# A change to a kernel

A Trainium2 kernel in raw Bass for eight cores. Each change is traced through the code before it is run; then its result is given, and at the end why.

## The inputs

From the reference program:

~~~python
D_MODEL = 2048
BATCH = 2
SEQ = 4096
DEPTH = 1
GLA_HEADS = 4
GLA_DK = D_MODEL // (2 * GLA_HEADS)
GLA_DV = D_MODEL // GLA_HEADS
GLA_RANK = 16
GLA_TAU = 16.0
GLA_CHUNK = 64
FOX_HEADS = 8
FOX_DH = 128
FOX_BLOCK = 128
D_FF = 5632
CONV_W = 3
PLE_DIM = 256
LN_EPS = 1e-5
RMS_EPS = 1e-6
ALPHA = (2 * DEPTH) ** 0.25
BETA = (8 * DEPTH) ** -0.25
GLA_QK = GLA_HEADS * GLA_DK
GLA_V = GLA_HEADS * GLA_DV
FOX_W = FOX_HEADS * FOX_DH
SPLITS = (GLA_QK, GLA_QK, GLA_V, GLA_V, GLA_RANK,
          FOX_W, FOX_W, FOX_W, FOX_HEADS,
          D_MODEL, D_MODEL)
N_IN = sum(SPLITS)
def setup_inputs(seed: int = 0) -> dict:
    key = jax.random.key(seed)
    ks = jax.random.split(key, 24)
    f32 = jnp.float32
    def nrm(k, shape, scale):
        return jax.random.normal(k, shape, f32) * scale
    L = DEPTH
    return {
        "x": nrm(ks[0], (BATCH, SEQ, D_MODEL), 1.0),
        "p": nrm(ks[1], (DEPTH, BATCH, SEQ, PLE_DIM), 1.0),
        "w_in": nrm(ks[2], (L, D_MODEL, N_IN), D_MODEL ** -0.5),
        "w_gla_lr": nrm(ks[3], (L, GLA_RANK, GLA_QK), GLA_RANK ** -0.5),
        "b_gla_lr": nrm(ks[4], (L, GLA_QK), 0.1),
        "gla_norm_g": 1.0 + nrm(ks[5], (L, GLA_DV), 0.02),
        "b_forget": jax.random.uniform(ks[6], (L, FOX_HEADS), f32, 1.0, 5.0),
        "w_branch_gla": nrm(ks[7], (L, GLA_V, D_MODEL), GLA_V ** -0.5),
        "w_branch_fox": nrm(ks[8], (L, FOX_W, D_MODEL), FOX_W ** -0.5),
        "w_out": nrm(ks[9], (L, D_MODEL, D_MODEL), BETA * D_MODEL ** -0.5),
        "ln1_g": 1.0 + nrm(ks[10], (L, D_MODEL), 0.02),
        "ln1_b": nrm(ks[11], (L, D_MODEL), 0.02),
        "w_gate": nrm(ks[12], (L, D_MODEL, D_FF), D_MODEL ** -0.5),
        "w_up": nrm(ks[13], (L, D_MODEL, D_FF), D_MODEL ** -0.5),
        "conv_w": nrm(ks[14], (L, CONV_W, D_FF), CONV_W ** -0.5),
        "conv_b": nrm(ks[15], (L, D_FF), 0.02),
        "w_down": nrm(ks[16], (L, D_FF, D_MODEL), BETA * D_FF ** -0.5),
        "ln2_g": 1.0 + nrm(ks[17], (L, D_MODEL), 0.02),
        "ln2_b": nrm(ks[18], (L, D_MODEL), 0.02),
        "w_ple_gate": nrm(ks[19], (L, D_MODEL, D_MODEL), D_MODEL ** -0.5),
        "w_ple_proj": nrm(ks[20], (L, PLE_DIM, D_MODEL), BETA * PLE_DIM ** -0.5),
    }
~~~

## The kernel

This version passes the check below. Parts that the changes do not touch are left out, as marked.

~~~python
import numpy as np
import concourse.bass as bass
import concourse.mybir as mybir
from concourse.bass_utils import run_bass_kernel_spmd
F32 = mybir.dt.float32
BF16 = mybir.dt.bfloat16
AF = mybir.ActivationFunctionType
ALU = mybir.AluOpType
D = 2048
S_LEN = 4096
NWIN = 4098
NOWN = 1026
HALO = 2
NREAL = 1024
OWN0 = NWIN - NOWN
NPRE = OWN0 // 128
QB = 114
NQ = NOWN // QB
NBLK = NPRE + NQ
# ... lines 20 to 24 left out
SCL = 128.0 ** -0.5
# ... lines 26 to 30 left out
def blk(b):
    return (b * 128, 128) if b < NPRE else (OWN0 + (b - NPRE) * QB, QB)
# ... lines 33 to 45 left out
    def up(self, name, *key, by=1):
        s = self.get(name)
        self.now[name] += by
        self.value[name, key] = self.now[name]
        return s, by
    def on(self, name, *key):
        return self.get(name), self.counted.get((name, key), 1)
# ... lines 53 to 58 left out
class Ring:
    def __init__(self, banks):
        self.banks, self.n, self.freed = banks, 0, {}
    def take(self):
        bank = self.banks[self.n % len(self.banks)]
        self.n += 1
        return bank, self.freed.pop(bank, None)
    def freed_by(self, bank, *signal):
        self.freed[bank] = signal
def emit(nc, F):
    def din(name, shape, dt=F32):
        return nc.dram_tensor(name, list(shape), dt, kind="ExternalInput").ap()
# ... lines 71 to 104 left out
    yT = nc.dram_tensor("yT", [D, NREAL], F32, kind="ExternalOutput").ap()
# ... lines 106 to 112 left out
    def sb(shape, dt, at=None):
        n = 1
        for s_ in shape[1:]:
            n *= s_
        nbytes = n * (2 if dt == BF16 else 4)
        off = (top[0] if at is None else at) + 31
        off = off // 32 * 32
        assert off + nbytes <= NA_BYTES, (off, nbytes)
        top[0] = off + nbytes
        v = arena[0:shape[0], off // 4:(off + nbytes) // 4]
        if dt == BF16:
            v = v.bitcast(BF16)
        if len(shape) == 3:
            v = v.rearrange("p (a b) -> p a b", a=shape[1])
# ... lines 127 to 133 stand in the diff
    trib = sb([128, 128], BF16)
    ones = sb([128, 128], F32)
    reset_own = sb([128, NOWN], F32)
    kmask = sb([128, NBLK], F32)
# ... lines 138 to 144 left out
    ln1g, ln1b, ln2g, ln2b = (sb([128, DC], F32) for _ in range(4))
# ... lines 146 to 149 left out
    ones33 = sb([128, NBLK], F32)
    assert top[0] <= 12288
    C0, C1, CEPS_LN, CEPS_RMS = (cst[:, i:i + 1] for i in range(4))
    OFF_XT = 12288
    OFF_OFT = OFF_XT + 32832
    OFF_OGT = OFF_OFT + 16416
    OFF_LOCAL = OFF_OGT + 32832
    XT = sb([128, DC, NOWN], BF16, at=OFF_XT)
    OFT = sb([128, 8, NOWN], BF16, at=OFF_OFT)
# ... lines 159 to 161 left out
    KT = sb([128, 4, NWIN], BF16, at=OFF_OGT)
    VA = sb([128, NBLK, 4, 130], BF16)
    QT = sb([128, 4, NOWN], BF16)
    LF = sb([128, NBLK, 8], F32)
    CK = sb([128, NBLK, 8], F32)
# ... lines 167 to 177 stand in the diff
    KH = sb([128, NPRE, 1024], BF16, at=OFF_LOCAL)
    XK = [sb([128, NPRE, 256], BF16) for _ in range(2)] + [sb([128, NPRE, 256], BF16, at=OFF_OGT + 12288 * k) for k in range(2)]
    OFF_MT = NA_BYTES - DC * 1024 * 2
    MT = sb([128, DC, 1024], BF16, at=OFF_MT)
    GLRP = [sb([32, 512], BF16, at=OFF_MT), sb([32, 512], BF16)]
    LP = [sb([128, 512], F32) for _ in range(2)]
    KHF = [sb([128, 512], BF16) for _ in range(2)]
    CP = [sb([128, 513], F32) for _ in range(8)]
# ... lines 186 to 219 left out
    SACC = [sb([128, 342], F32) for _ in range(2)]
    QACC = [sb([128, 342], F32) for _ in range(2)]
    SQ1 = [sb([128, 342], F32) for _ in range(2)]
# ... lines 223 to 232 left out
    WP4 = [sb([128, 2816], BF16) for _ in range(4)]
    SACC2 = sb([128, NREAL], F32)
    QACC2 = sb([128, NREAL], F32)
    SQ2 = [sb([128, 512], F32) for _ in range(2)]
# ... lines 237 to 239 left out
    YO = [sb([128, 512], F32) for _ in range(4)]
    SGT = [sb([128, 512], F32) for _ in range(2)]
    WPP = sb([128, DC, 256], BF16, at=OFF_GE)
# ... lines 243 to 260 stand in the diff
    gla_panels, panel_end = [], {}
    for h in range(4):
        for what in ("k", "q", "v0", "v1", "r0", "r1"):
            gla_panels.append((what, h))
# ... lines 265 to 269 left out
    for grp in range(2):
# ... lines 271 to 287 left out
    def pe_program(pe):
        ring = Ring([0, 1, 2, 3, 4])
        acc = Ring([5, 6])
        def project(key, frees, out_cols, free, w, act, kc, ready=lambda dc: None):
            bank, busy = ring.take()
# ... lines 293 to 299 left out
            ring.freed_by(bank, *frees)
        barrier(pe, "pe", 0)
        for hp in range(2):
            for ti, (t0, n) in enumerate(FOX_TILES):
                X = XTF[ti % 2]
                def x_ready(dc):
                    if dc % 4 == 0:
# ... lines 307 to 312 stand in the diff
                if ti == 0:
                    pe.wait_ge(*F.on("wv_in", hp))
                for tb, b in enumerate(tile_blks(t0, n)):
                    r0, rows = blk(b)[0] - t0, blk(b)[1]
                    project(("v", hp, ti, tb), ("out_v_dve" if tb % 2 else "out_v_act", hp, ti, tb), rows, 512, lambda dc: X[:, dc, r0:r0 + rows],
                            lambda dc: WPF[1][:, dc, :], DC)
                if hp == 0:
                    for tb, b in enumerate(tile_blks(t0, n)):
                        r0, rows = blk(b)[0] - t0, blk(b)[1]
                        if ti == 0 and tb == 0:
                            pe.wait_ge(*F.on("wff_in"))
                        project(("ff", hp, ti, tb), ("out_ff", ti, tb), rows, 8, lambda dc: X[:, dc, r0:r0 + rows],
                                lambda dc: WFF[:, dc, :], DC)
                if t0 >= OWN0:
                    if t0 == OWN0:
# ... lines 328 to 331 left out
            if hp == 0:
                LFf = LF.rearrange("p b h -> p (b h)")
                pe.wait_ge(*F.on("lf", NBLK - 1))
                for k, m in enumerate((tri, ones)):
                    bank, busy = ring.take()
# ... lines 337 to 339 left out
                    pe.matmul(ps[bank][:, 0:NBLK * 8], lhsT=m, rhs=LFf, start=True, stop=True).then_inc(*F.up("grp", "cum", k))
                    ring.freed_by(bank, "out_cum", k)
            pe.wait_ge(*F.on("out_k_act", hp, 8, 2))
            pe.wait_ge(*F.on("out_k_dve", hp, 8, 3))
            pe.wait_ge(*F.on("out_v_act", hp, 8, 2))
            pe.wait_ge(*F.on("out_v_dve", hp, 8, 1))
# ... lines 346 to 391 stand in the diff
        for ai, (a, n) in enumerate(ttiles(NOWN)):
            project(("glr", ai), ("out_glr", ai), 16, n, lambda dc: WG16[:, dc, :], lambda dc: XT[:, dc, a:a + n], DC,
                    (lambda dc: pe.wait_ge(*F.on("xt_in%d" % (dc // 4)))) if ai == 0 else lambda dc: None)
        for h in range(4):
            for kc in range(2):
                col = h * 256 + kc * 128
                for ai, (a, n) in enumerate(ttiles(NOWN)):
                    bank, busy = ring.take()
# ... lines 400 to 406 left out
                    ring.freed_by(bank, "out_z", h, kc, ai)
# ... lines 408 to 415 left out
                for tb in range(NQ):
                    bank, busy = ring.take()
# ... lines 418 to 441 left out
            for tb in range(NQ):
# ... lines 443 to 454 left out
                po, busy = acc.take()
# ... lines 456 to 509 left out
        for grp in range(2):
# ... lines 511 to 542 left out
    def pe_prefix(pe):
        small, big, turned = Ring([0, 1]), Ring([2, 3, 4, 5]), Ring([6, 7])
        pe.wait_ge(*F.on("wg16_in"))
        lag = 3
# ... lines 547 to 590 left out
        ring = Ring(list(range(8)))
# ... lines 592 to 606 left out
    def pe_sums(pe, ring, which, ai, sums, squares, q_by):
        for what, src, by in (("s", sums, "ln_dve"), ("q", squares, q_by)):
# ... lines 609 to 612 left out
            pe.wait_ge(*F.on(by, what + "acc", which, ai, DC - 1))
            n = 342 if which == 1 else 512
            pe.matmul(ps[bank][:, 0:n], lhsT=ones, rhs=src, start=True, stop=True).then_inc(*F.up("grp", "ln", which, what, ai))
            ring.freed_by(bank, "ln_dve", "mu" if what == "s" else "var", which, ai)
    def act_program(act):
        barrier(act, "act", 0)
        for hp in range(2):
            for ti, (t0, n) in enumerate(FOX_TILES):
                for h in (0, 2):
                    act.wait_ge(*F.on("grp", "k", hp, ti, h))
                    act.copy(out=KT[:, h, t0:t0 + n], in_=ps[bank_of["k", hp, ti, h]][:, 0:n]).then_inc(*F.up("out_k_act", hp, ti, h))
                for tb, b in list(enumerate(tile_blks(t0, n)))[::2]:
                    rows = blk(b)[1]
                    act.wait_ge(*F.on("grp", "v", hp, ti, tb))
                    act.copy(out=VA[0:rows, b, :, 0:128],
                             in_=ps[bank_of["v", hp, ti, tb]][0:rows, 0:512].rearrange("p (h d) -> p h d", h=4)).then_inc(
                                 *F.up("out_v_act", hp, ti, tb))
                if hp == 0:
                    for tb, b in enumerate(tile_blks(t0, n)):
                        rows = blk(b)[1]
                        act.wait_ge(*F.on("out_ff", ti, tb))
                        act.wait_ge(*F.on("lf0"))
                        act.activation(out=t8[0:rows], in_=t8[0:rows], func=AF.Exp, scale=-1.0, bias=C0[0:rows]).then_inc(*F.up("t8e", ti, tb))
                        act.wait_ge(*F.on("t8e", ti, tb))
                        act.activation(out=LF[0:rows, b, :], in_=t8[0:rows], func=AF.Ln, scale=1.0, bias=C1[0:rows]).then_inc(*F.up("lf", b))
                if t0 >= OWN0:
                    for h in (0, 2):
# ... lines 640 to 662 stand in the diff
            act.wait_ge(*F.on("grp", "glr", ai))
            if ai == 0:
                act.wait_ge(*F.on("glr0"))
            act.copy(out=GLR[0:16, a:a + n], in_=ps[bank_of["glr", ai]][0:16, 0:n]).then_inc(*F.up("out_glr", ai))
        B3 = Bb.rearrange("p (b t) -> p b t", t=QB)
        for h in range(4):
            for kc in range(2):
                for ai, (a, n) in enumerate(ttiles(NOWN)):
# ... lines 671 to 673 left out
                    act.activation(out=Lb[:, a:a + n], in_=ps[bank_of["z", h, kc, ai]][:, 0:n], func=AF.Exp, scale=-1.0,
                                   bias=nblr[:, h * 2 + kc:h * 2 + kc + 1]).then_inc(*F.up("out_z", h, kc, ai))
                act.wait_ge(*F.on("out_z", h, kc, 2))
                act.activation(out=Lb, in_=Lb, func=AF.Ln, scale=1.0, bias=C1).then_inc(*F.up("lsp", h, kc))
                act.wait_ge(*F.on("dcum", h, kc))
                act.activation(out=Db, in_=Db, func=AF.Exp, scale=1.0 / 16, bias=C0).then_inc(*F.up("dexp", h, kc))
                if kc == 0 and h:
                    act.wait_ge(*F.on("state", h - 1, NQ - 2, 1))
                act.activation(out=EBL[:, kc, 0:NQ], in_=B3[:, :, QB - 1], func=AF.Exp, scale=-1.0 / 16, bias=C0).then_inc(*F.up("ebl", h, kc))
                act.activation(out=EN, in_=Bb, func=AF.Exp, scale=1.0 / 16, bias=C0).then_inc(*F.up("en", h, kc))
                act.activation(out=EP, in_=Bb, func=AF.Exp, scale=-1.0 / 16, bias=C0).then_inc(*F.up("ep", h, kc))
                for tb in range(1, NQ, 2):
                    act.wait_ge(*F.on("grp", "kt", h, kc, tb))
                    act.copy(out=KHt[0:QB, tb, kc * 128:(kc + 1) * 128], in_=ps[bank_of["kt", h, kc, tb]][0:QB, 0:64].bitcast(BF16)).then_inc(
                        *F.up("out_kt_act", h, kc, tb))
            for half in range(2):
                for tb in range(1, NQ, 2):
                    act.wait_ge(*F.on("grp", "gv", h, half, tb))
                    act.copy(out=Vh[0:QB, tb, half * 256:(half + 1) * 256], in_=ps[bank_of["gv", h, half, tb]][0:QB, 0:256]).then_inc(
# ... lines 693 to 695 left out
            for vc in range(4):
                for ai, (a, n) in enumerate(ttiles(NOWN)):
                    act.wait_ge(*F.on("grp", "gr", h, vc, ai))
                    act.activation(out=SG[:, vc, a:a + n], in_=ps[bank_of["gr", h, vc, ai]][:, 0:n], func=AF.Silu, scale=1.0,
                                   bias=C0).then_inc(*F.up("out_gr", h, vc, ai))
# ... lines 701 to 704 left out
            for tb in range(NQ):
                act.wait_ge(*F.on("go", h, tb))
                for vc in range(4):
# ... lines 708 to 713 left out
                    act.activation(out=SQ, in_=ps[bank_of["go", h, tb]][:, vc * QB:(vc + 1) * QB], func=AF.Square, scale=1.0,
                                   bias=C0).then_inc(*F.up("gsq", h, tb, vc))
# ... lines 716 to 726 left out
        for dch in range(DC):
            for ai, (a, n) in enumerate(ttiles(NOWN)):
                prev = (dch, ai - 1) if ai else (dch - 1, 2)
# ... lines 730 to 756 left out
        for grp in range(2):
# ... lines 758 to 780 left out
        for k, (dch, ai) in enumerate(ple_order):
# ... lines 782 to 787 left out
            act.activation(out=R2[:, dch, ai * 512:ai * 512 + 512], in_=R2[:, dch, ai * 512:ai * 512 + 512], func=AF.Identity,
                           scale=ln2g[:, dch:dch + 1], bias=ln2b[:, dch:dch + 1]).then_inc(*F.up("ln_act", "x2f", k))
# ... lines 790 to 795 left out
    def act_prefix(act):
        for i in range(len(steps) + 1):
            if i < len(steps):
# ... lines 799 to 809 left out
                act.activation(out=LP[i % 2], in_=LP[i % 2], func=AF.Ln, scale=1.0, bias=C1).then_inc(*F.up("pre_act", "plsp", i))
            if i >= 1:
                k = i - 1
                act.wait_ge(*F.on("pre_dve", "pcum", k))
                act.activation(out=LP[k % 2], in_=CP[steps[k][1]][:, 0:512], func=AF.Exp, scale=-1.0 / 16, bias=C0).then_inc(*F.up("pre_act", "pdec", k))
        for xc in range(NXC):
            for k in (1, 3):
                act.wait_ge(*F.on("pre_pe", "pm", xc, k))
                act.copy(out=MT[:, xc * 2 + k // 2, 512:1024], in_=ps[bank_of["m", xc, k]]).then_inc(*F.up("pre_act", "mt_act", xc, k))
    def act_rstd(act, which, ai, RS):
        act.wait_ge(*F.on("ln_dve", "var", which, ai))
        act.activation(out=RS, in_=RS, func=AF.Ln, scale=1.0, bias=CEPS_LN).then_inc(*F.up("ln_act", "lnvar", which, ai))
        act.wait_ge(*F.on("ln_act", "lnvar", which, ai))
        act.activation(out=RS, in_=RS, func=AF.Exp, scale=-0.5, bias=C0).then_inc(*F.up("ln_act", "rstd", which, ai))
    def act_affine1(act, ai, dch):
        a, n = ttiles(NOWN)[ai]
        act.wait_ge(*F.on("ln_dve", "xn", 1, ai, dch))
        act.activation(out=X1b[:, dch, a:a + n], in_=R1[:, dch, a:a + n], func=AF.Identity, scale=ln1g[:, dch:dch + 1],
                       bias=ln1b[:, dch:dch + 1]).then_inc(*F.up("ln_act", "x1", ai, dch))
    def act_affine2(act, ai, dch):
        act.wait_ge(*F.on("ln_dve", "xn", 2, ai, dch))
        act.activation(out=X2b[:, dch, HALO + ai * 512:HALO + ai * 512 + 512], in_=R2[:, dch, ai * 512:ai * 512 + 512], func=AF.Identity,
                       scale=ln2g[:, dch:dch + 1], bias=ln2b[:, dch:dch + 1]).then_inc(*F.up("ln_act", "x2", ai, dch))
    def dve_program(dve):
# ... lines 834 to 836 left out
        for i, v in enumerate((0.0, 1.0, 1e-5, 1e-6)):
            dve.memset(cst[:, i:i + 1], v)
        dve.wait_ge(*F.on("consts_sp"))
# ... lines 840 to 847 stand in the diff
                    dve.wait_ge(*F.on("grp", "k", hp, ti, h))
                    dve.tensor_copy(out=KT[:, h, t0:t0 + n], in_=ps[bank_of["k", hp, ti, h]][:, 0:n]).then_inc(*F.up("out_k_dve", hp, ti, h))
                for tb, b in list(enumerate(tile_blks(t0, n)))[1::2]:
                    rows = blk(b)[1]
                    dve.wait_ge(*F.on("grp", "v", hp, ti, tb))
                    dve.tensor_copy(out=VA[0:rows, b, :, 0:128],
                                    in_=ps[bank_of["v", hp, ti, tb]][0:rows, 0:512].rearrange("p (h d) -> p h d", h=4)).then_inc(
                                        *F.up("out_v_dve", hp, ti, tb))
                if hp == 0:
                    for tb, b in enumerate(tile_blks(t0, n)):
                        rows = blk(b)[1]
# ... lines 859 to 861 left out
                        dve.tensor_tensor(out=t8[0:rows], in0=ps[bank_of["ff", hp, ti, tb]][0:rows, 0:8], in1=bfor[0:rows], op=ALU.add).then_inc(
                            *F.up("out_ff", ti, tb))
                if t0 >= OWN0:
                    for h in (1, 3):
                        dve.wait_ge(*F.on("grp", "q", hp, ti, h))
                        dve.tensor_copy(out=QT[:, h, t0 - OWN0:t0 - OWN0 + n], in_=ps[bank_of["q", hp, ti, h]][:, 0:n]).then_inc(
                            *F.up("out_q_dve", hp, ti, h))
            if hp == 0:
                dve.wait_ge(*F.on("grp", "cum", 1))
                dve.tensor_copy(out=TOT.rearrange("p b h -> p (b h)"), in_=ps[bank_of["cum", 1]][:, 0:NBLK * 8]).then_inc(*F.up("out_cum", 1))
                dve.wait_ge(*F.on("out_cum", 1))
                for h in range(8):
                    m = dve.tensor_tensor_scan(out=INC[:, :, h], data0=ones33, data1=TOT[:, :, h], initial=0.0, op0=ALU.mult, op1=ALU.add)
                m.then_inc(*F.up("inc"))
                dve.wait_ge(*F.on("inc"))
                dve.tensor_tensor(out=CK, in0=INC, in1=TOT, op=ALU.subtract).then_inc(*F.up("ck", 0))
                dve.wait_ge(*F.on("ck", 0))
                dve.tensor_tensor(out=CK.rearrange("p b h -> p (b h)"), in0=CK.rearrange("p b h -> p (b h)"),
                                  in1=ps[bank_of["cum", 0]][:, 0:NBLK * 8], op=ALU.add).then_inc(*F.up("out_cum", 0))
# ... lines 881 to 929 stand in the diff
        B3 = Bb.rearrange("p (b t) -> p b t", t=QB)
        for h in range(4):
            for kc in range(2):
# ... lines 933 to 935 left out
                dve.tensor_tensor_scan(out=Bb, data0=reset_own, data1=Lb, initial=0.0, op0=ALU.mult, op1=ALU.add).then_inc(*F.up("bcum", h, kc))
                dve.wait_ge(*F.on("bcum", h, kc))
                dve.tensor_tensor(out=Db.rearrange("p (b t) -> p b t", t=QB), in0=B3, in1=B3[:, :, QB - 1:QB].broadcast_to([128, NQ, QB]),
                                  op=ALU.subtract).then_inc(*F.up("dcum", h, kc))
                for ai, (a, n) in enumerate(ttiles(NOWN)):
                    dve.wait_ge(*F.on("grp", "gk", h, kc, ai))
                    dve.wait_ge(*F.on("dexp", h, kc))
                    if ai == 0 and h:
                        dve.wait_ge(*F.on("grp", "kt", h - 1, kc, NQ - 1))
                    pk = ps[bank_of["gk", h, kc, ai]]
                    dve.tensor_tensor(out=KHT[:, kc, a:a + n], in0=pk[:, 0:n], in1=Db[:, a:a + n], op=ALU.mult).then_inc(*F.up("khat", h, kc, ai))
                    dve.wait_ge(*F.on("en", h, kc))
                    if ai == 0 and kc == 0 and h:
                        dve.wait_ge(*F.on("go", h - 1, NQ - 1))
                    dve.tensor_tensor(out=KNT[:, kc, a:a + n], in0=pk[:, 0:n], in1=EN[:, a:a + n], op=ALU.mult).then_inc(*F.up("knot", h, kc, ai))
                    dve.wait_ge(*F.on("grp", "gq", h, kc, ai))
                    dve.wait_ge(*F.on("ep", h, kc))
                    dve.scalar_tensor_tensor(out=QPT[:, kc, a:a + n], in0=ps[bank_of["gq", h, kc, ai]][:, 0:n], scalar=256.0 ** -0.5,
                                             in1=EP[:, a:a + n], op0=ALU.mult, op1=ALU.mult).then_inc(*F.up("qhat", h, kc, ai))
                for tb in range(0, NQ, 2):
# ... lines 956 to 969 left out
            for tb in range(NQ):
# ... lines 971 to 977 left out
                po = ps[bank_of["go", h, tb]]
# ... lines 979 to 1045 left out
        for grp in range(2):
# ... lines 1047 to 1076 left out
                    dve.tensor_tensor(out=HB[:, fl, a:a + n], in0=ps[bank_of["up", grp, fl, ai]][:, 0:n], in1=GE[:, a:a + n], op=ALU.mult).then_inc(
                        *F.up("out_up", grp, fl, ai))
# ... lines 1079 to 1121 left out
    def dve_prefix(dve):
# ... lines 1123 to 1126 left out
        for i in range(len(steps) + 4):
            if i < len(steps):
# ... lines 1129 to 1137 left out
                dve.tensor_tensor_scan(out=CP[c][:, 1:513], data0=C1.broadcast_to([128, 512]), data1=LP[i % 2], initial=CP[c][:, 0:1],
                                       op0=ALU.mult, op1=ALU.add).then_inc(*F.up("pre_dve", "pcum", i))
            if 1 <= i <= len(steps):
# ... lines 1141 to 1145 left out
                dve.tensor_tensor(out=KHF[k % 2], in0=ps[bank_of["pk", k]], in1=LP[k % 2], op=ALU.mult).then_inc(*F.up("pre_dve", "khf", k))
# ... lines 1147 to 1150 left out
                dve.tensor_copy(out=KH[:, t * 4:t * 4 + 4, c * 128:c * 128 + 128],
                                in_=ps[bank_of["pt", k]][:, 0:256].bitcast(BF16).rearrange("p (b f) -> p b f", b=4)).then_inc(*F.up("pre_dve", "kh", k))
        for xc in range(NXC):
# ... lines 1154 to 1159 stand in the diff
            dve.wait_ge(*F.on("ln_dve", "xn", which, ai - 1, DC - 1))
        dve.tensor_scalar(out=MU[:, 0:n], in0=ps[bank_of["ln", which, "s", ai]][:, 0:n], scalar1=1.0 / D, scalar2=None, op0=ALU.mult).then_inc(
            *F.up("ln_dve", "mu", which, ai))
        dve.wait_ge(*F.on("ln_dve", "mu", which, ai))
        dve.tensor_tensor(out=RS[:, 0:n], in0=MU[:, 0:n], in1=MU[:, 0:n], op=ALU.mult).then_inc(*F.up("ln_dve", "mu2", which, ai))
        dve.wait_ge(*F.on("ln_dve", "mu2", which, ai))
        dve.wait_ge(*F.on("grp", "ln", which, "q", ai))
        dve.scalar_tensor_tensor(out=RS[:, 0:n], in0=ps[bank_of["ln", which, "q", ai]][:, 0:n], scalar=1.0 / D, in1=RS[:, 0:n],
                                 op0=ALU.mult, op1=ALU.subtract).then_inc(*F.up("ln_dve", "var", which, ai))
        dve.wait_ge(*F.on("ln_act", "rstd", which, ai))
    def dve_apply(dve, which, ai, dch, r, MU, RS):
        n = 342 if which == 1 else 512
        dve.wait_ge(*F.on("ln_act", "sq", which, ai, dch))
        dve.tensor_tensor(out=r, in0=r, in1=MU[:, 0:n], op=ALU.subtract).then_inc(*F.up("ln_dve", "xd", which, ai, dch))
        dve.wait_ge(*F.on("ln_dve", "xd", which, ai, dch))
        dve.tensor_tensor(out=r, in0=r, in1=RS[:, 0:n], op=ALU.mult).then_inc(*F.up("ln_dve", "xn", which, ai, dch))
    def pool_program(pool):
        pool.dma_start(out=ident[:], in_=ident_d).then_inc(*F.up("consts_pool", 0, by=16))
        pool.dma_start(out=trib[:], in_=tri_d).then_inc(*F.up("consts_pool", 1, by=16))
# ... lines 1179 to 1183 left out
        for hp in range(2):
# ... lines 1185 to 1292 left out
def kernel(x, p, w_in, w_gla_lr, b_gla_lr, gla_norm_g, b_forget, w_branch_gla, w_branch_fox, w_out,
# ... lines 1294 to 1334 left out
    for c in range(8):
# ... lines 1336 to 1343 left out
        for i in range(NBLK):
            t0, n = blk(i)
# ... lines 1346 to 1348 left out
        back = xw[:OWN0][::-1]
# ... lines 1350 to 1363 left out
~~~

## The check

Each version is built for the chip and then run in the instruction-level simulator with its race detector on. The run must end, and the outputs must be finite and agree with the reference within bounds. A version can fail by a data race, a semaphore race, a deadlock, NaN or inf, wrong values, a read of memory that it has not written, or a refusal by the build. The simulator fills memory that was never written with NaN and refuses most reads of bytes that still belong to an earlier tile.

## Change 1, to the kernel above

~~~diff
--- before.py
+++ after.py
@@ -127,7 +127,9 @@
         elif len(shape) == 4:
             v = v.rearrange("p (a b c) -> p a b c", a=shape[1], b=shape[2])
         return v
-    ps = [nc.alloc_psum_tensor("ps%d" % i, [128, 512], F32)[:, :] for i in range(8)]
+    psum = nc.alloc_psum_tensor("psum", [128, 8 * 512], F32)[:, :]
+    ps = [psum[:, 512 * i:512 * i + 512] for i in range(8)]
+    pairs = [psum[:, 1024 * i:1024 * i + 1024].rearrange("p (a n) -> p a n", a=2) for i in range(2)]
     bank_of = {}
     ident = sb([128, 128], BF16)
     tri = sb([128, 128], F32)
@@ -167,11 +169,15 @@
     TOT = sb([128, NBLK, 8], F32)
     INC = sb([128, NBLK, 8], F32)
     WFF = sb([128, DC, 8], BF16)
-    BI = [sb([128, NBLK], F32) for _ in range(2)]
-    PT4 = [sb([128, 512], BF16) for _ in range(3)]
-    TMP = [sb([128, 512], F32) for _ in range(2)]
-    ON = [sb([128, 128], BF16) for _ in range(2)]
-    sm = sb([128, 8], F32)
+    EB = TOT[:, 0:NPRE, :]
+    FQ = sb([128, NQ, 8], F32)
+    BI = [sb([128, NQ, NQ], F32) for _ in range(2)]
+    PP = [sb([128, 2, 342], BF16) for _ in range(3)]
+    PO = [sb([128, 1026], BF16) for _ in range(2)]
+    TMP = [sb([128, 1026], F32) for _ in range(2)]
+    OP = sb([128, 3, 130], F32)
+    RD = sb([128, 4], F32)
+    ON = [sb([128, 3, 128], BF16) for _ in range(2)]
     t8 = sb([128, 8], F32)
     WPF = [sb([128, DC, 512], BF16) for _ in range(3)]
     WGK = sb([128, DC, 1024], BF16, at=OFF_OGT)
@@ -243,18 +249,28 @@
     X2b = X1b
     items = []
     for h in range(4):
-        for i in range(NQ):
-            qb = NPRE + i
-            js = list(range(0, qb + 1, 4))
-            for gi, j0 in enumerate(js):
-                items.append((h, i, qb, j0, min(4, qb + 1 - j0), gi == 0, gi == len(js) - 1))
+        for t in range(3):
+            own = [("own", h, t, 3 * g) for g in range(t + 1)]
+            pre = [("pre", h, t, 2 * g) for g in range(NPRE // 2)]
+            items += pre[:4] + own + pre[4:]
     n_it = len(items)
+    nth, first_it, last_it = [], {}, {}
+    for it, (kind, h, t, b) in enumerate(items):
+        nth.append(sum(1 for x in items[:it] if x[0] == kind))
+        first_it.setdefault((kind, h, t), it)
+        last_it[kind, h, t] = it
+    pre_its = [it for it in range(n_it) if items[it][0] == "pre"]
+    own_its = [it for it in range(n_it) if items[it][0] == "own"]
+    n_pre, n_own = len(pre_its), len(own_its)
+    tail = {last_it["pre", h, t]: (h, t) for h in range(4) for t in range(3)}
+    def own_cols(t, j):
+        if j < 3 * t:
+            return (j % 3) * 342, 0
+        return (0, 342, 570)[j - 3 * t], j - 3 * t
     x_used = {}
     for hp in range(2):
         for ti, (t0, n) in enumerate(FOX_TILES):
             x_used[hp, ti] = ("q", hp, ti, 3) if t0 >= OWN0 else ("v" if hp else "ff", hp, ti, len(tile_blks(t0, n)) - 1)
-    ends = [(hp, kk) for hp in range(2) for kk in range(n_it) if items[kk][6]]
-    on_before = {e: ends[i - 2] if i >= 2 else None for i, e in enumerate(ends)}
     steps = [(t, c) for t in range(NRT) for c in range(8)]
     gla_heads = [(h, kc) for h in range(4) for kc in range(2)]
     before = dict(zip(gla_heads[1:], gla_heads))
@@ -307,6 +323,9 @@
                         pe.wait_ge(*F.on("x_in%d%d" % (ti % 2, dc // 4), hp, ti))
                 if ti == 0:
                     pe.wait_ge(*F.on("wk_in", hp))
+                    if hp:
+                        pe.wait_ge(*F.on("att_dve", "oft", 0, 11))
+                        ring.freed.clear()
                 for h in range(4):
                     project(("k", hp, ti, h), ("out_k_dve" if h % 2 else "out_k_act", hp, ti, h), 128, n, lambda dc: WPF[0][:, dc, h * 128:h * 128 + 128],
                             lambda dc: X[:, dc, 0:n], DC, x_ready if h == 0 else lambda dc: None)
@@ -346,46 +365,71 @@
             pe.wait_ge(*F.on("out_q_act", hp, 8, 2))
             pe.wait_ge(*F.on("out_q_dve", hp, 8, 3))
             if hp == 0:
-                pe.wait_ge(*F.on("va1"))
+                pe.wait_ge(*F.on("out_cum", 0))
+            slots = Ring([0, 1])
             for kk in range(n_it + 2):
                 if kk < n_it:
-                    h, i, qb, j0, nj, first, last = items[kk]
-                    bank, busy = ring.take()
-                    bank_of["s", hp, kk] = bank
-                    if busy:
-                        pe.wait_ge(*F.on(*busy))
-                    for jj in range(nj):
-                        t0, rows = blk(j0 + jj)
-                        m = pe.matmul(ps[bank][0:rows, jj * QB:(jj + 1) * QB], lhsT=KT[:, h, t0:t0 + rows],
-                                      rhs=QT[:, h, i * QB:(i + 1) * QB], start=True, stop=True)
-                    m.then_inc(*F.up("grp", "s", hp, kk))
-                    ring.freed_by(bank, "out_s", hp, kk)
+                    kind, h, t, b = items[kk]
+                    if kind == "pre":
+                        slot, busy = slots.take()
+                        bank_of["s", hp, kk] = slot
+                        if busy:
+                            pe.wait_ge(*F.on(*busy))
+                        for k in range(2):
+                            m = pe.matmul(pairs[slot][:, k, 0:342], lhsT=KT[:, h, (b + k) * 128:(b + k + 1) * 128],
+                                          rhs=QT[:, h, t * 342:t * 342 + 342], start=True, stop=True)
+                        m.then_inc(*F.up("grp", "s", hp, kk))
+                        slots.freed_by(slot, "att_act", "pre", hp, kk)
+                    else:
+                        for j in range(b, b + 3):
+                            slot, busy = slots.take()
+                            bank_of["so", hp, kk, j] = slot
+                            if busy:
+                                pe.wait_ge(*F.on(*busy))
+                            q0 = t * 342 + own_cols(t, j)[1] * QB
+                            pe.matmul(pairs[slot][0:QB, 0, 0:t * 342 + 342 - q0], lhsT=KT[:, h, OWN0 + j * QB:OWN0 + (j + 1) * QB],
+                                      rhs=QT[:, h, q0:t * 342 + 342], start=True, stop=True).then_inc(*F.up("grp", "so", hp, kk, j))
+                            slots.freed_by(slot, "att_dve", "biased", hp, kk, j)
                 if kk >= 2:
                     it = kk - 2
-                    h, i, qb, j0, nj, first, last = items[it]
-                    if first:
-                        pa, busy = acc.take()
+                    kind, h, t, b = items[it]
+                    acc = ps[4 + 2 * ((h * 3 + t) % 2) + (kind == "own")]
+                    first, last = it == first_it[kind, h, t], it == last_it[kind, h, t]
+                    if first and it == first_it["pre", h, t] and (hp, h * 3 + t) >= (0, 2):
+                        n2 = hp * 12 + h * 3 + t - 2
+                        pe.wait_ge(*F.on("att_dve", "mixed", n2 // 12, n2 % 12))
+                    if kind == "pre":
+                        if t == 0 and b == 0:
+                            pe.wait_ge(*F.on("att_dve", "vs", hp, h))
+                        pe.wait_ge(*F.on("att_act", "pre", hp, it))
+                        for k in range(2):
+                            for i in range(3):
+                                m = pe.matmul(acc[0:QB, i * 130:i * 130 + 130], lhsT=PP[nth[it] % 3][:, k, i * QB:(i + 1) * QB], rhs=VA[:, b + k, h, :],
+                                              start=(first and k == 0 and i == 0), stop=(last and k == 1), skip_group_check=True)
+                    else:
+                        pe.wait_ge(*F.on("att_act", "own", hp, it))
+                        if last:
+                            pe.wait_ge(*F.on("att_dve", "masked", hp, it))
+                        for j in range(b, b + 3):
+                            c0, i0 = own_cols(t, j)
+                            for i in range(i0, 3):
+                                c = c0 + (i - i0) * QB
+                                m = pe.matmul(acc[0:QB, i * 130:i * 130 + 130], lhsT=PO[nth[it] % 2][0:QB, c:c + QB], rhs=VA[0:QB, NPRE + j, h, :],
+                                              start=(first and j == b and i == 0), stop=(j == 3 * t + i), skip_group_check=True)
+                    m.then_inc(*F.up("pv", hp, it))
+                for back, lag in ((6, 0), (2, 1)):
+                    it = kk - back
+                    if it in tail and (it < n_it - 1) == (lag == 0):
+                        h, t = tail[it]
+                        slot, busy = slots.take()
+                        bank_of["ot", hp, h, t] = slot
                         if busy:
                             pe.wait_ge(*F.on(*busy))
-                    bank_of["po", hp, it] = pa
-                    if last:
-                        pe.wait_ge(*F.on("masked", hp, it))
-                    else:
-                        pe.wait_ge(*F.on("exp", hp, it))
-                    for jj in range(nj):
-                        rows = blk(j0 + jj)[1]
-                        m = pe.matmul(ps[pa][0:QB, 0:130], lhsT=PT4[it % 3][0:rows, jj * QB:(jj + 1) * QB], rhs=VA[0:rows, j0 + jj, h, :],
-                                      start=(first and jj == 0), stop=(last and jj == nj - 1))
-                    m.then_inc(*F.up("pv", hp, it))
-                    if last:
-                        acc.freed_by(pa, "on", hp, it)
-                        bank, busy = ring.take()
-                        bank_of["ot", hp, it] = bank
-                        if busy:
-                            pe.wait_ge(*F.on(*busy))
-                        pe.wait_ge(*F.on("on", hp, it))
-                        pe.transpose(ps[bank][:, 0:QB // 2].bitcast(BF16), ON[(h * NQ + i) % 2][0:QB, :], ident[0:QB, 0:QB]).then_inc(*F.up("grp", "ot", hp, it))
-                        ring.freed_by(bank, "out_ot" + ("_act" if i % 2 else "_dve"), hp, it)
+                        pe.wait_ge(*F.on("att_dve", "on", hp, h * 3 + t))
+                        for i in range(3):
+                            m = pe.transpose(pairs[slot][:, 0, i * 57:i * 57 + 57].bitcast(BF16), ON[(h * 3 + t) % 2][0:QB, i, :], ident[0:QB, 0:QB])
+                        m.then_inc(*F.up("grp", "ot", hp, h, t))
+                        slots.freed_by(slot, "att_dve", "oft", hp, h * 3 + t)
         barrier(pe, "pe", 1)
         pe_prefix(pe)
         ring, acc = Ring([0, 1, 2, 3, 4]), Ring([5, 6])
@@ -640,23 +684,28 @@
                         act.wait_ge(*F.on("grp", "q", hp, ti, h))
                         act.copy(out=QT[:, h, t0 - OWN0:t0 - OWN0 + n], in_=ps[bank_of["q", hp, ti, h]][:, 0:n]).then_inc(
                             *F.up("out_q_act", hp, ti, h))
-            for kk in range(n_it + 1):
-                if kk < n_it:
-                    h, i, qb, j0, nj, first, last = items[kk]
-                    rows = blk(j0)[1]
-                    act.wait_ge(*F.on("out_s", hp, kk))
-                    if kk >= 3:
-                        act.wait_ge(*F.on("pv", hp, kk - 3))
-                    elif hp == 1:
-                        act.wait_ge(*F.on("pv", 0, n_it - 1))
-                    act.activation(out=PT4[kk % 3][0:rows, 0:nj * QB], in_=TMP[kk % 2][0:rows, 0:nj * QB], func=AF.Exp, scale=1.0, bias=C0[0:rows]).then_inc(
-                        *F.up("exp", hp, kk))
-                if kk >= 1:
-                    h, i, qb, j0, nj, first, last = items[kk - 1]
-                    if last and i % 2:
-                        act.wait_ge(*F.on("grp", "ot", hp, kk - 1))
-                        act.copy(out=OFT[:, hp * 4 + h, i * QB:(i + 1) * QB],
-                                 in_=ps[bank_of["ot", hp, kk - 1]][:, 0:QB // 2].bitcast(BF16)).then_inc(*F.up("out_ot_act", hp, kk - 1))
+            if hp == 0:
+                act.wait_ge(*F.on("att_dve", "eb"))
+                act.activation(out=EB.rearrange("p b h -> p (b h)"), in_=EB.rearrange("p b h -> p (b h)"), func=AF.Exp, scale=1.0, bias=C0).then_inc(
+                    *F.up("att_act", "eb"))
+                act.activation(out=FQ.rearrange("p b h -> p (b h)"), in_=FQ.rearrange("p b h -> p (b h)"), func=AF.Exp, scale=1.0, bias=C0).then_inc(
+                    *F.up("att_act", "fq"))
+            for kk, (kind, h, t, b) in enumerate(items):
+                if kind == "pre":
+                    act.wait_ge(*F.on("grp", "s", hp, kk))
+                    n3 = hp * n_pre + nth[kk] - 3
+                    if n3 >= 0:
+                        act.wait_ge(*F.on("pv", n3 // n_pre, pre_its[n3 % n_pre]))
+                    act.activation(out=PP[nth[kk] % 3], in_=pairs[bank_of["s", hp, kk]][:, :, 0:342], func=AF.Exp, scale=SCL, bias=C0).then_inc(
+                        *F.up("att_act", "pre", hp, kk))
+                else:
+                    n = 1026 if b < 3 * t else 684
+                    act.wait_ge(*F.on("att_dve", "biased", hp, kk, b + 2))
+                    n2 = hp * n_own + nth[kk] - 2
+                    if n2 >= 0:
+                        act.wait_ge(*F.on("pv", n2 // n_own, own_its[n2 % n_own]))
+                    act.activation(out=PO[nth[kk] % 2][0:QB, 0:n], in_=TMP[nth[kk] % 2][0:QB, 0:n], func=AF.Exp, scale=1.0, bias=C0[0:QB]).then_inc(
+                        *F.up("att_act", "own", hp, kk))
         barrier(act, "act", 1)
         act_prefix(act)
         for ai, (a, n) in enumerate(ttiles(NOWN)):
@@ -840,8 +889,7 @@
         dve.tensor_scalar(out=nblr[:], in0=nblr[:], scalar1=-1.0, scalar2=None, op0=ALU.mult)
         barrier(dve, "dve", 0)
         dve.memset(LF, 0.0).then_inc(*F.up("lf0"))
-        dve.memset(VA[:, :, :, 128:130], 1.0).then_inc(*F.up("va1"))
-        nbi = 0
+        dve.memset(VA[:, :, :, 128:130], 1.0).then_inc(*F.up("va1", 0))
         for hp in range(2):
             for ti, (t0, n) in enumerate(FOX_TILES):
                 for h in (1, 3):
@@ -881,49 +929,71 @@
                 dve.wait_ge(*F.on("out_cum", 0))
                 dve.tensor_tensor(out=CK, in0=CK, in1=kmask.unsqueeze(2).broadcast_to([128, NBLK, 8]), op=ALU.add).then_inc(*F.up("ck", 1))
                 dve.wait_ge(*F.on("ck", 1))
-            for kk in range(n_it + 1):
-                if kk < n_it:
-                    h, i, qb, j0, nj, first, last = items[kk]
-                    hg = hp * 4 + h
-                    w_, rows = nj * QB, blk(j0)[1]
-                    if first:
-                        bi = nbi % 2
-                        nbi += 1
-                        dve.tensor_scalar(out=BI[bi], in0=CK[:, :, hg], scalar1=INC[:, qb, hg:hg + 1], scalar2=None,
-                                          op0=ALU.subtract).then_inc(*F.up("bi", hp, kk))
-                        dve.wait_ge(*F.on("bi", hp, kk))
-                    dve.wait_ge(*F.on("grp", "s", hp, kk))
-                    if kk >= 2:
-                        dve.wait_ge(*F.on("exp", hp, kk - 2))
-                    elif hp:
-                        dve.wait_ge(*F.on("exp", 0, n_it - 1))
-                    dve.scalar_tensor_tensor(out=TMP[kk % 2][0:rows, 0:w_].rearrange("p (j t) -> p j t", j=nj),
-                                             in0=ps[bank_of["s", hp, kk]][0:rows, 0:w_].rearrange("p (j t) -> p j t", j=nj), scalar=SCL,
-                                             in1=BI[bi][0:rows, j0:j0 + nj].unsqueeze(2).broadcast_to([rows, nj, QB]),
-                                             op0=ALU.mult, op1=ALU.add).then_inc(*F.up("out_s", hp, kk))
-                    if last:
-                        dve.wait_ge(*F.on("exp", hp, kk))
-                        dve.tensor_tensor(out=PT4[kk % 3][0:QB, w_ - QB:w_], in0=PT4[kk % 3][0:QB, w_ - QB:w_], in1=trib[0:QB, 0:QB], op=ALU.mult).then_inc(
-                            *F.up("masked", hp, kk))
-                if kk >= 1:
-                    h, i, qb, j0, nj, first, last = items[kk - 1]
-                    if last:
-                        it = kk - 1
-                        po = ps[bank_of["po", hp, it]]
-                        q = (h * NQ + i) % 2
-                        dve.wait_ge(*F.on("pv", hp, it))
-                        dve.tensor_scalar(out=sm[0:QB, 0:1], in0=po[0:QB, 128:129], scalar1=1e-30, scalar2=None, op0=ALU.max).then_inc(*F.up("sm0", hp, it))
-                        dve.wait_ge(*F.on("sm0", hp, it))
-                        dve.reciprocal(out=sm[0:QB, 1:2], in_=sm[0:QB, 0:1]).then_inc(*F.up("sm1", hp, it))
-                        dve.wait_ge(*F.on("sm1", hp, it))
-                        prev = on_before[hp, it]
-                        if prev:
-                            dve.wait_ge(*F.on("grp", "ot", *prev))
-                        dve.tensor_scalar(out=ON[q][0:QB, :], in0=po[0:QB, 0:128], scalar1=sm[0:QB, 1:2], scalar2=None, op0=ALU.mult).then_inc(*F.up("on", hp, it))
-                        if not i % 2:
-                            dve.wait_ge(*F.on("grp", "ot", hp, it))
-                            dve.tensor_copy(out=OFT[:, hp * 4 + h, i * QB:(i + 1) * QB],
-                                            in_=ps[bank_of["ot", hp, it]][:, 0:QB // 2].bitcast(BF16)).then_inc(*F.up("out_ot_dve", hp, it))
+            if hp == 0:
+                dve.tensor_tensor(out=EB, in0=CK[:, 0:NPRE, :], in1=INC[:, NPRE - 1:NPRE, :].broadcast_to([128, NPRE, 8]), op=ALU.subtract)
+                dve.tensor_tensor(out=FQ, in0=INC[:, NPRE - 1:NPRE, :].broadcast_to([128, NQ, 8]), in1=INC[:, NPRE:NBLK, :], op=ALU.subtract).then_inc(
+                    *F.up("att_dve", "eb"))
+                dve.wait_ge(*F.on("att_act", "fq"))
+            for h in range(4):
+                v = VA[:, 0:NPRE, h, :]
+                dve.tensor_tensor(out=v, in0=v, in1=EB[:, :, hp * 4 + h:hp * 4 + h + 1].broadcast_to([128, NPRE, 130]), op=ALU.mult).then_inc(
+                    *F.up("att_dve", "vs", hp, h))
+                if h == 0:
+                    dve_own_bias(dve, hp, 0)
+            for kk in range(n_it + 2):
+                if kk < n_it and items[kk][0] == "own":
+                    kind, h, t, b = items[kk]
+                    if t == 0 and h:
+                        dve_own_bias(dve, hp, h)
+                    n2 = hp * n_own + nth[kk] - 2
+                    if n2 >= 0:
+                        dve.wait_ge(*F.on("att_act", "own", n2 // n_own, own_its[n2 % n_own]))
+                    dve.wait_ge(*F.on("att_dve", "bi", hp, h))
+                    for j in range(b, b + 3):
+                        c0, i0 = own_cols(t, j)
+                        ni = 3 - i0
+                        dve.wait_ge(*F.on("grp", "so", hp, kk, j))
+                        dve.scalar_tensor_tensor(out=TMP[nth[kk] % 2][0:QB, c0:c0 + ni * QB].rearrange("p (i t) -> p i t", i=ni),
+                                                 in0=pairs[bank_of["so", hp, kk, j]][0:QB, 0, 0:ni * QB].rearrange("p (i t) -> p i t", i=ni), scalar=SCL,
+                                                 in1=BI[h % 2][0:QB, j, 3 * t + i0:3 * t + 3].unsqueeze(2).broadcast_to([QB, ni, QB]),
+                                                 op0=ALU.mult, op1=ALU.add).then_inc(*F.up("att_dve", "biased", hp, kk, j))
+                    if b == 3 * t:
+                        dve.wait_ge(*F.on("att_act", "own", hp, kk))
+                        p = PO[nth[kk] % 2]
+                        for c in (0, 342, 570):
+                            dve.tensor_tensor(out=p[0:QB, c:c + QB], in0=p[0:QB, c:c + QB], in1=trib[0:QB, 0:QB], op=ALU.mult).then_inc(
+                                *F.up("att_dve", "masked", hp, kk))
+                if kk - 1 in tail:
+                    h, t = tail[kk - 1]
+                    n = h * 3 + t
+                    acc = 4 + 2 * (n % 2)
+                    dve.wait_ge(*F.on("pv", hp, kk - 1))
+                    dve.tensor_copy(out=OP[0:QB], in_=ps[acc][0:QB, 0:390].rearrange("p (i d) -> p i d", i=3)).then_inc(*F.up("att_dve", "op", hp, n))
+                    dve.wait_ge(*F.on("att_dve", "op", hp, n))
+                    for i in range(3):
+                        dve.scalar_tensor_tensor(out=OP[0:QB, i, :], in0=OP[0:QB, i, :], scalar=FQ[0:QB, 3 * t + i, hp * 4 + h:hp * 4 + h + 1],
+                                                 in1=ps[acc + 1][0:QB, i * 130:i * 130 + 130], op0=ALU.mult, op1=ALU.add).then_inc(
+                                                     *F.up("att_dve", "mixed", hp, n))
+                    dve.wait_ge(*F.on("att_dve", "mixed", hp, n))
+                    dve.tensor_scalar(out=RD[0:QB, 0:3], in0=OP[0:QB, :, 128], scalar1=1e-30, scalar2=None, op0=ALU.max).then_inc(*F.up("att_dve", "sum", hp, n))
+                    dve.wait_ge(*F.on("att_dve", "sum", hp, n))
+                    dve.reciprocal(out=RD[0:QB, 0:3], in_=RD[0:QB, 0:3]).then_inc(*F.up("att_dve", "rec", hp, n))
+                    dve.wait_ge(*F.on("att_dve", "rec", hp, n))
+                    n2 = hp * 12 + n - 2
+                    if n2 >= 0:
+                        dve.wait_ge(*F.on("grp", "ot", n2 // 12, n2 % 12 // 3, n2 % 3))
+                    for i in range(3):
+                        dve.tensor_scalar(out=ON[n % 2][0:QB, i, :], in0=OP[0:QB, i, 0:128], scalar1=RD[0:QB, i:i + 1], scalar2=None, op0=ALU.mult).then_inc(
+                            *F.up("att_dve", "on", hp, n))
+                for it in (kk - 7, kk - 2):
+                    if it in tail and (it < n_it - 1) == (it == kk - 7):
+                        h, t = tail[it]
+                        dve.wait_ge(*F.on("grp", "ot", hp, h, t))
+                        dve.tensor_copy(out=OFT[:, hp * 4 + h, t * 342:t * 342 + 342],
+                                        in_=pairs[bank_of["ot", hp, h, t]][:, 0, 0:171].bitcast(BF16)).then_inc(*F.up("att_dve", "oft", hp, h * 3 + t))
+            if hp == 0:
+                dve.wait_ge(*F.on("pv", 0, n_it - 1))
+                dve.memset(VA[:, :, :, 128:130], 1.0).then_inc(*F.up("va1", 1))
         barrier(dve, "dve", 1)
         dve.memset(GLR, 0.0).then_inc(*F.up("glr0"))
         dve_prefix(dve)
@@ -1154,6 +1224,14 @@
             for k in (0, 2):
                 dve.wait_ge(*F.on("pre_pe", "pm", xc, k))
                 dve.tensor_copy(out=MT[:, xc * 2 + k // 2, 0:512], in_=ps[bank_of["m", xc, k]]).then_inc(*F.up("pre_dve", "mt_dve", xc, k))
+    def dve_own_bias(dve, hp, h):
+        hg = hp * 4 + h
+        if h >= 2:
+            dve.wait_ge(*F.on("att_dve", "biased", hp, last_it["own", h - 2, 2], 8))
+        elif hp:
+            dve.wait_ge(*F.on("att_dve", "biased", 0, last_it["own", h + 2, 2], 8))
+        dve.tensor_tensor(out=BI[h % 2], in0=CK[:, NPRE:NBLK, hg:hg + 1].broadcast_to([128, NQ, NQ]),
+                          in1=INC[:, NPRE:NBLK, hg].unsqueeze(1).broadcast_to([128, NQ, NQ]), op=ALU.subtract).then_inc(*F.up("att_dve", "bi", hp, h))
     def dve_stats(dve, which, ai, n, MU, RS):
         dve.wait_ge(*F.on("grp", "ln", which, "s", ai))
         if ai:
~~~

### Trace

1. The diff, hunk by hunk.
 - PSUM becomes one tensor; `ps` are its 2 KiB banks, and `pairs[0]`/`pairs[1]` cover banks 0-1 and 2-3.
 - Locals: `EB` aliases `TOT[:, 0:NPRE]`; `FQ`, `BI`, `PP`, `PO`, `TMP`, `OP`, `RD`, `ON` are new or resized.
 - `items` becomes prefix and own items per (h, t), with `tail`, `nth`, `own_cols`.
 - PE, hp 1: waits for `oft` 0, 11 and clears `ring.freed`.
 - PE attention: two-slot ring `slots`, accumulators in banks 4 to 7, transposes delayed by 6 items.
 - ACT: exponentials of `EB`, `FQ`, `PP`, `PO`, signalled on `att_act`.
 - DVE: `va1` keyed, `VA` scaled by `EB`, own bias, mask, mixing, `oft` copies delayed by 7 items; new `dve_own_bias`.

2. Space. `KT` starts at 12288+32832+16416 = 61536 and ends at 94320. With 32-byte alignment `VA` ends at 128656, `QT` at 136880, `INC` at 141120, `WFF` at 141376, `FQ` at 141664, `BI` at 142340, `PP` at 146488, `PO` at 150628, `TMP` at 158888, `OP` at 160472, `RD` at 160496, `ON` at 162048, `t8` at 162080 and `WPF` at 211232. `NA_BYTES` and lines 186 onward are left out. Against the roughly 208 KiB that the Trainium skill's SBUF page calls usable, about 1,600 bytes remain. Nothing printed refuses it.

3. Arithmetic. The old bias was `CK_j - INC[qb]`. Now the prefix part carries `EB = exp(CK_j - INC[NPRE-1])` inside `VA`, columns 128:130 included, and `FQ = exp(INC[NPRE-1] - INC[qb])` multiplies the sum in `OP`; the product is the same factor. `LF` is Ln(1+Exp(-x)), non-negative, so both exponents are at most 0 apart from `kmask`. Numerator and denominator agree.

4. Accumulation. Three 130-column outputs share a bank, and only `i == 0` of the first matmul has `start`. By the skill's PSUM page this clears the bits of the bank over the written quadrants, so the first writes for i = 1, 2 overwrite. All outputs use 114 partitions. `OP` reads 390 written columns. Correct.

5. Does scaling of `VA` in hp 1 race with the ACT copies, since the `fq` wait is only under `hp == 0`? DVE last waits for `grp q` (8, 3). In tile 8 the groups run k0-3, v0-2, q0-3 on five banks, so q2 reuses v0's bank and PE has waited for `out_v_act` (8, 0). Prefix tiles come before that on ACT, and `VA[:, 0:NPRE]` leaves out the own blocks. The order holds through PE. The second `va1` memset waits for the last `pv`, and PE's `vs` wait covers it.

6. Bank reuse at the phase change. Before attention PE waits for the last k, v and q copies and `out_cum` 0, so banks 0 to 4 are drained. On the way back `oft` (0, 11) follows every DVE reader, and the ACT readers precede the last `pv`. Clearing `ring.freed` loses nothing.

7. Own columns. For t = 2, b = 6: j = 6 takes columns 0:342, j = 7 takes 342:570, j = 8 takes 570:684; the exponential covers 684 and the three masks start at 0, 342, 570. PE waits for `masked` on the last own item, and a repeated key leaves the final value. No unwritten byte is read.

8. The two-slot ring, by hand. Head 0: t = 0 has 12+1 items, 0 to 12, with tail 12. t = 1 has 12+2, 13 to 26, with tail 26. t = 2 has 12+3: pre 27-30, own 31, 32, 33, pre 34-41. PE turns a tail at `kk = it + 6`, and DVE copies it at `kk = it + 7`.
 First trip, tail 12: PE transposes at kk = 18, where item 18 is own (17 and 18 are the own items of t = 1). At kk = 19 the item is pre; PE may wait for `oft` (0, 0) there or at 20, and DVE at kk = 19 has no own work and reaches the copy. Good.

9. Middle trip, tail 26. Can a slot wait for a copy that stands behind the slot's own consumer? PE at kk = 32 issues three `so` for j = 3, 4, 5 on slots x, 1-x, x, then pv(30), then the `back` = 6 loop finds 26 in `tail`: `slot, busy = slots.take()` gives 1-x, and afterwards `slots.freed_by(slot, "att_dve", "oft", hp, h * 3 + t)` with n = 1.
 PE at kk = 33 starts with item 33, own, b = 6. j = 6 takes x, freed by `biased` (32, 5), and goes. j = 7 takes 1-x, and `pe.wait_ge(*F.on(*busy))` waits for `oft` (0, 1).

10. Where is `oft` (0, 1) raised? In DVE's loop `for it in (kk - 7, kk - 2)`, at kk = 33, at the end of that iteration. At kk = 32, `kk - 7` is 25, not a tail; `kk - 2` = 30 is none either. Before it, in kk = 33, DVE runs the own block of item 33: for j = 6 it waits for `so`, writes `TMP` and raises `biased`; for j = 7 it stands at `dve.wait_ge(*F.on("grp", "so", hp, kk, j))`.
 PE raises that `so` only after the slot wait. So PE waits for DVE's `oft`, and DVE waits for PE's `so` (33, 7).

11. Can anything else meet the wait? `att_dve` is raised by DVE alone in the printed lines, in program order, and the value of `oft` (0, 1) counts the increments for j = 7, j = 8 and the masks before it. DVE stops below that value. ACT cannot help: own item 33 waits for `biased` (33, 8). Both engines execute waits in stream order, so the cycle does not depend on timing. It recurs for each h at t = 1 to 2.

12. Is an earlier stop possible? At kk = 31 and 32 slots are freed by pre exponentials and `biased`, raised in step. ACT's `PP` waits trail by three and its `PO` waits by two; PE's pv lags by two. No earlier cycle appears. ACT's two-bank PSUM read is allowed by the skill's advanced-details page, which says one instruction may read several banks. No race stood out in steps 5 to 7.

13. Weighing. The scaling, masks and bank hand-overs close. The slot cycle at item 33 of hp 0 is certain on every schedule: PE needs `oft` (0, 1) for its `so` of j = 7, and DVE needs that `so` before it issues `oft`. The forecast is a hang, about a sixth of the way into the first pass's items. The lines left out on `F` and the sizes weaken this only slightly.

Verdict before the run: it deadlocks (chance of passing: 4 in 100).

### Result

The version deadlocked.

~~~text
DeadlockException: Deadlock detected!
simulate(): machine quiescent with 5 timeline(s) still parked — deadlock:
  Core 0: PE waits for DVE, DVE waits for PE.
  Core 0: PE is stuck at I-2381 (EventSemaphore, just before kernel.py:390): att_dve (Sem128) is 47 and must be >= 53. DVE I-27828 (TensorScalarPtr, kernel.py:956) would add 1, but comes 1 instruction after I-27827, where DVE is stuck; 425 more instructions would add to it.
  Core 0: DVE is stuck at I-27827 (EventSemaphore, just before kernel.py:956): grp (Sem110) is 162 and must be >= 163. PE I-2382 (Matmult, kernel.py:390) would add 1, but comes 1 instruction after I-2381, where PE is stuck; 1471 more instructions would add to it.
  Core 0: SP is stuck at I-34360 (EventSemaphore): end_pe (Sem100) is 1 and must be >= 2. PE I-7197 (Drain, just after kernel.py:430) would add 1, but comes 4816 instructions after I-2381, where PE is stuck; 3 more instructions would add to it.
  Core 0: ACT is stuck at I-24095 (EventSemaphore, just before kernel.py:707): att_dve (Sem128) is 47 and must be >= 49. DVE I-27828 (TensorScalarPtr, kernel.py:956) would add 1, but comes 1 instruction after I-27827, where DVE is stuck; 425 more instructions would add to it.
  Core 0: PL is stuck at I-33635 (EventSemaphore, just before kernel.py:1273): grp (Sem110) is 162 and must be >= 352. PE I-2382 (Matmult, kernel.py:390) would add 1, but comes 1 instruction after I-2381, where PE is stuck; 1471 more instructions would add to it.
~~~

## Trying a fix

Steps 9 and 10 found it: `att_dve` 47 is `biased` (33, 6), PE's 53 is `oft` (0, 1), and DVE's `grp` 163 is `so` (33, 7). The copy has to precede item 33's own block, so DVE must copy at `kk - 6`.

~~~diff
--- before.py
+++ after.py
@@ -986,6 +986,6 @@
                         dve.tensor_scalar(out=ON[n % 2][0:QB, i, :], in0=OP[0:QB, i, 0:128], scalar1=RD[0:QB, i:i + 1], scalar2=None, op0=ALU.mult).then_inc(
                             *F.up("att_dve", "on", hp, n))
-                for it in (kk - 7, kk - 2):
-                    if it in tail and (it < n_it - 1) == (it == kk - 7):
+                for it in (kk - 6, kk - 2):
+                    if it in tail and (it < n_it - 1) == (it == kk - 6):
                         h, t = tail[it]
                         dve.wait_ge(*F.on("grp", "ot", hp, h, t))
~~~

At `kk` 32 PE's transpose needs only `biased` (32, 4) for its slot and an old `on`; DVE then copies before item 33. Tails 12 and 41 meet at `kk` 18 and 47 without a cycle, and the last tail keeps its lag. No count or byte changes, and buffer reuse still has its waits. The remaining risk is a race or a wrong value that the hang hid, which weighs little. Chance of passing: 86 in 100.

The patched version passed the check.

The run confirms that the copy at `kk - 6` ends the deadlock with no race or wrong value in the simulator; it was not run on a chip. The patch cures the fault and gives up one iteration of slack between transpose and copy. "The copy has to precede item 33's own block" and "DVE must copy at `kk - 6`" are both too strong: for this tail any place in DVE's stream after `biased` (32, 4) and before its wait for `so` (33, 7) would do. "No count or byte changes" holds for totals only: `oft` (0, 1) moves from 53 to 47.

## Why change 1 failed

The rule that decides the case: each engine meets its waits in stream order, so the release of a slot must be issued before the releasing engine waits for work that needs that slot. The code gives the order and the message bears it out.

Before the change, the score groups and transposes shared the five banks 0 to 4 with one bank per item, and the copy came at most one item after the tail. The bank of a transpose was not needed again until five takes later.

A chip would hang as well: the Trainium skill's page on debugging hangs lists unsatisfiable semaphore waits as a cause.

The trace in hindsight. The forecast was right, and by the real cause. Steps 9 to 11 decided it.

Step 13 is false in "about a sixth of the way into the first pass's items": item 33 of 168 is about a fifth.

Step 5 rested partly on left-out lines, the `busy` wait inside `project`. Step 2 did too: `NA_BYTES` and parts of the later layout are not printed.

The result settles the build doubt of step 2, since the program was built and simulated. The patched version keeps the accumulation, scaling and masking of steps 3 to 7 and passes, so the simulator found no fault there.

To carry over. When a change shares a slot ring between several kinds of work, makes the ring smaller or delays the release of a slot, list both engines' waits in stream order around the point where the release falls due, and check that the release is issued before the releasing engine waits for work that needs that slot.
